# A change to a kernel

A Trainium2 kernel in raw Bass. Each change is traced through the code before it is run; then its result is given, and at the end why.

## The inputs

From the reference program:

~~~python
D_MODEL = 1024
BATCH = 1
SEQ = 512
DEPTH = 2
N_MIXERS = 3
N_A = len(range(0, DEPTH, N_MIXERS))
N_B = len(range(1, DEPTH, N_MIXERS))
N_C = len(range(2, DEPTH, N_MIXERS))
N_SUBLAYERS = 3
N_MOD = 3
CONV_WIDTH = 31
N_HEADS = 16
HEAD_DIM = D_MODEL // N_HEADS
Q_BLOCK = 128
POOL_WINDOWS = (2, 4, 8, 16)
POOL_GROUPS = len(POOL_WINDOWS)
POOL_GROUP_DIM = D_MODEL // POOL_GROUPS
D_FF = ((8 * D_MODEL // 3 + 127) // 128) * 128
EPS = 1e-6
kernel_name = "hybrid_conv_stickbreak_pool_macaron"
_drawn_inputs = setup_inputs
def setup_inputs(seed: int = 0) -> dict:
    key = jax.random.key(seed)
    ks = jax.random.split(key, 26)
    n = lambda k, shape, s: jax.random.normal(k, shape, jnp.float32) * s
    D, F, G = D_MODEL, D_FF, POOL_GROUP_DIM
    return {
        "x": n(ks[0], (BATCH, SEQ, D), 1.0),
        "c": n(ks[1], (BATCH, D), 1.0),
        "cond_w": n(ks[2], (D, D), D ** -0.5),
        "cond_b": n(ks[3], (D,), 0.02),
        "ada_w": n(ks[4], (DEPTH, D, N_SUBLAYERS * N_MOD * D), 0.1 * D ** -0.5),
        "ada_b": n(ks[5], (DEPTH, N_SUBLAYERS * N_MOD * D), 0.02),
        "norm_g": 1.0 + n(ks[6], (DEPTH, N_SUBLAYERS, D), 0.02),
        "ffn_w1": n(ks[7], (DEPTH, 2, D, F), D ** -0.5),
        "ffn_w3": n(ks[8], (DEPTH, 2, D, F), D ** -0.5),
        "ffn_w2": n(ks[9], (DEPTH, 2, F, D), F ** -0.5),
        "a_w_in": n(ks[10], (N_A, D, 2 * D), D ** -0.5),
        "a_b_in": n(ks[11], (N_A, 2 * D), 0.02),
        "a_dw": n(ks[12], (N_A, CONV_WIDTH, D), CONV_WIDTH ** -0.5),
        "a_dw_b": n(ks[13], (N_A, D), 0.02),
        "a_ln_g": 1.0 + n(ks[14], (N_A, D), 0.02),
        "a_ln_b": n(ks[15], (N_A, D), 0.02),
        "a_w_out": n(ks[16], (N_A, D, D), D ** -0.5),
        "a_b_out": n(ks[17], (N_A, D), 0.02),
        "b_w_qkv": n(ks[18], (N_B, D, 3 * D), D ** -0.5),
        "b_q_g": 1.0 + n(ks[19], (N_B, HEAD_DIM), 0.02),
        "b_k_g": 1.0 + n(ks[20], (N_B, HEAD_DIM), 0.02),
        "b_w_o": n(ks[21], (N_B, D, D), D ** -0.5),
        "p_w": n(ks[22], (N_C, POOL_GROUPS, G, G), G ** -0.5),
        "p_b": n(ks[23], (N_C, POOL_GROUPS, G), 0.02),
        "p_scale": 1.0 + n(ks[24], (N_C, D), 0.1),
    }
def setup_inputs(seed=0):
    import zlib
    import numpy as np
    out = dict(_drawn_inputs(seed))
    spreads = {}
    factors = {'cond_b': 8.0,
     'a_b_in': 4.394,
     'a_ln_g': 4.194,
     'a_ln_b': 4.71,
     'a_b_out': 2.816,
     'b_q_g': 8.0,
     'b_k_g': 22.63}
    for name, (base, spread) in spreads.items():
        noise = np.random.default_rng([zlib.crc32(name.encode()), seed]).standard_normal(out[name].shape)
        drawn = base * np.exp(spread * noise) if base else spread * noise
        out[name] = __import__('jax').numpy.asarray(drawn.astype(out[name].dtype))
    for name, factor in factors.items():
        out[name] = (out[name] * factor).astype(out[name].dtype)
    return out
~~~

## The kernel

This version passes the check below. Parts that the changes do not touch are left out, as marked.

~~~python
from contextlib import ExitStack
import numpy as np
import concourse.bass as bass
from concourse import mybir
F32 = mybir.dt.float32
F32R = mybir.dt.float32r
U32 = mybir.dt.uint32
ALU = mybir.AluOpType
ACT = mybir.ActivationFunctionType
P = 128
S = 512
D = 1024
F = 2816
KD = D // P
KF = F // P
HF = KF // 2
W = 31
PB = [5] * 6 + [6] * 2
TV = [W - 4 * b for b in PB]
PB_AT = [4 * sum(PB[:c]) for c in range(KD)]
PBM = max(PB)
PIVOT = 4
LAG = 2
CENTRED = {6: (0, 1, 2, 3, 4), 7: (5,)}
HEADS = 16
HD = D // HEADS
EPS = 1e-6
EXP_LN_SET = 6
NEG = -1.0e30
SIGNLESS = 0x7FFFFFFF
SLAB = KD * 2 * P
DOWN = HF * P
GW = 512
NFFN = 4
PIECE = [slice(512, 1280), slice(0, 512)]
QL = S + (S - P) + P + (S - 2 * P)
N_UP = [0, 50, 88, 142]
N_DOWN = [n + KF for n in N_UP]
N_CONV = N_DOWN[0] + 2 * KD
N_OUT = N_CONV + KD
N_QKV = N_DOWN[2] + 2 * KD
N_WO = N_QKV + 12
assert N_UP[1] == N_OUT + 4 and N_UP[2] == N_DOWN[1] + 2 * KD and N_UP[3] == N_WO + 4
VEC = {}
# ... lines 45 to 49 left out
NVEC = _at
START = [0, 1, 4, 5, 2, 3]
START_AT = [(0, 1), (2, 3), (4, 5), (6, 7), (8, 9), (0, 1)]
START_USE = [1, 1, 1, 1, 1, 2]
STEP0 = 1
Q_FFN = [6, 20, 31]
Q_BODIES = [11, 11, 7, 0]
Q_DOWN = 17
ENTRY = {0: 0, 1: 1, 3: 2, 4: 3, 5: 4, 6: 5}
FIRST = {0: N_UP[0], 1: N_CONV, 3: N_UP[1], 4: N_UP[2], 5: N_QKV, 6: N_UP[3]}
FFN_ENTRY = [0, 3, 4, 6]
MODS = {0: (0, 0), 1: (0, 1), 3: (0, 2), 4: (1, 0), 5: (1, 1), 6: (1, 2)}
def trunk(nc, x_in, up_in, down_in, mix_in, ada_in, vec_in, dw_in, dwb_in, con_in, ind_in, sel_in, out):
    ctx = ExitStack()
    with ctx:
        def sb(name, shape, dt=F32):
            return ctx.enter_context(nc.sbuf_tensor(name, shape, dt))
        def sem(name):
            return ctx.enter_context(nc.semaphore(name))
        x = sb("x", [P, KD, S])
        with nc.sbuf_tensor("stk0", [P, 6, S], F32R) as stk0:
            pass
        act_tmp = sb("act_tmp", [P, 2, S])
        with nc.sbuf_tensor("sq_tmp", [P, 2, S], F32) as sq_tmp:
            pass
        parts = sb("parts", [P, 2, S], F32R)
        ss = sb("ss", [P, S])
# ... lines 77 to 97 left out
        with ExitStack() as scope:
            def ov(name, shape, dt=F32):
                return scope.enter_context(nc.sbuf_tensor(name, shape, dt))
# ... lines 101 to 152 left out
        K_HI, K_LO, Q_HI, Q_LO = range(4)
        ps = ctx.enter_context(nc.psum_tensor("ps", [P, 8, S], F32))
# ... lines 155 to 176 left out
        lo_done = sem("lo_done")
# ... lines 178 to 185 left out
        ss_step = sem("ss_step")
# ... lines 187 to 191 left out
        stat_done = sem("stat_done")
# ... lines 193 to 209 left out
        fac_kept = sem("fac_kept")
        u0_done = sem("u0_done")
# ... lines 212 to 262 left out
        def vcol(name, i, n=1):
            return vec[:, VEC[name] + i:VEC[name] + i + n]
        def mod(layer, sub, which, i=0, n=KD):
            at = ((layer * 3 + sub) * 3 + which) * KD + i
            return mods[:, at:at + n]
        def f32(ap):
            return ap.bitcast(F32)
        def z_of(t, p):
            base = 3 * S * (t % 2)
            return zps[:, base + PIECE[p].start:base + PIECE[p].stop]
        def spread_bank(b):
            return down_ps[b % 2] if b < KD or b >= 14 else ps[:, 6 + b % 2, :]
        def restack(queue, c, groups):
            queue.wait_ge(u_done, c + 1)
            if c >= 3:
                queue.wait_ge(tapp_done, c - 2)
            n = S + PB[c] - 1
            for g in groups:
                for j in range(4):
                    at = TV[c] + PB[c] * j
                    queue.dma_start(u_blk[32 * j:32 * j + 32, c % 3, g, 0:n],
                                    u[32 * g:32 * g + 32, c % 2, at:at + n]).then_inc(ublk_s[c % 2], 16)
        def h_parts(m):
            return 4 * m + (4 if m > 2 else 0)
        def h_odd_parts(m):
            return 4 * m - (4 if m > 2 else 0)
        def ss_steps(m):
            return 6 * m
        def entry(m):
            return (e_hi, e_lo) if m in (3, 6) else (h_hi, h_lo)
        shift_acc = act_tmp[:, 1, 0:2 * P]
        bias_ps = ps[:, 7, 16:18]
        c_wide, e_wide = (ada_acc[:, 32 * KD * i:32 * KD * (i + 1)].rearrange("p (k r) -> p k r", r=32) for i in range(2))
        def wide(ap):
            return ap.rearrange("p (k r) -> p k r", r=1).broadcast_to((P, KD, 32))
        def bias_steps(m):
            return ENTRY[m] + 1 + (2 if m else 0)
        def qk_square(c):
            return (sq_tmp if c % 4 >= 2 else sq_qk)[:, c % 2, :]
        def t_buf(c):
            return (sq_tmp if c % 4 >= 2 else act_tmp)[:, c % 2, :]
        @block.sync
        def _(sp):
            def load(n, src, cols=SLAB):
                if n >= 2:
                    sp.wait_ge(lo_done, n - 1)
                sp.dma_start(raw[n % 2][:, 0:cols], src).then_inc(raw_s[n % 2], 16)
            def load_ada(a):
                sp.wait_ge(ada_step, 4 * a + (STEP0 - 48))
                sp.dma_start(ada_raw[:, :, :].rearrange("p k n -> p (k n)"), ada_in[a, :, :]).then_inc(ada_s, 16)
            def up_loads(j, i, ada):
                for s in range(2):
                    sp.wait_ge(lo_done, N_UP[j] + 2 * i + s + 1)
                    sp.dma_start(raw[s][:, :], up_in[KF * j + 2 * i + 2 + s, :, :]).then_inc(raw_s[s], 16)
                    if ada:
                        load_ada(2 * (Q_FFN[j] + i) + s)
# ... lines 319 to 340 left out
            def load_group(n):
                for s in range(2):
                    b, a = START_AT[n][s], 2 * START[n] + s
                    if START_USE[n] == 2:
                        sp.wait_ge(ada_sum, 1)
                    sp.dma_start(stage[b][:, :, :].rearrange("p k n -> p (k n)"), ada_in[a, :, :]).then_inc(stage_s[b], 16)
# ... lines 347 to 407 left out
            for s in range(2):
                load(N_UP[3] + s, up_in[3 * KF + s, :, :])
            ffn_loads(3)
            for d in range(KD):
                sp.wait_ge(x_done, 5 * KD + d + 1)
                sp.dma_start(out[:, d, :], x[:, d, :]).then_inc(out_s, 16)
            sp.wait_ge(out_s, 16 * KD)
        @block.gpsimd
        def _(pool):
            pool.memset(eps_col, EPS).then_inc(ones_done, 1)
            pool.memset(ones[:, :], 1.0).then_inc(ones_done, 1)
            def squares(m, c):
                if c == 0 or c == KD - 1:
                    return
                pool.wait_ge(sq_done, KD * m + c + 1)
                if c > 1:
                    pool.wait_ge(ss_step, ss_steps(m) + c - 1)
                a = sq_tmp[:, 0, :] if c == 1 else ss[:, :]
                pool.tensor_tensor(ss[:, :], a, sq_tmp[:, c % 2, :], ALU.add).then_inc(ss_step, 1)
            def h_odds(m):
                for c in range(1, KD, 2):
                    pool.wait_ge(hhi_done, KD * m + c + 1)
                    pool.tensor_tensor(h_lo[:, c, :], t_buf(c), f32(h_hi[:, c, :]), ALU.subtract) \
                        .then_inc(h_odd_done, 1)
# ... lines 432 to 435 left out
            def v_add(c):
                pool.wait_ge(v_done, c + 1)
                if c > 1:
                    pool.wait_ge(vsum_step, c - 1)
                if c == PIVOT:
                    pool.wait_ge(pivot_done, 1)
                a = v[:, 0, :] if c == 1 else v_sum[:, :]
                pool.tensor_tensor(v_sum[:, :], a, v[:, c, :], ALU.add).then_inc(vsum_step, 1)
            pool.wait_ge(eye_done, 4)
            pool.wait_ge(dw_s, 32)
            def tap_matrices(c):
                if c >= 2:
                    pool.wait_ge(tapp_done, c - 1)
                n = 4 * PB[c]
                pool.tensor_tensor(
                    taps_w[:, c % 2, 0:n * 32].rearrange("p (t m) -> p t m", t=n),
                    eye_blk[:, :].rearrange("p (t m) -> p t m", t=1).broadcast_to((P, n, 32)),
                    dw_blk[:, PB_AT[c]:PB_AT[c] + n].rearrange("p (t m) -> p t m", m=1).broadcast_to((P, n, 32)),
                    ALU.mult).then_inc(tapw_done, 1)
            def distance_add(c):
                pool.wait_ge(sq_done, KD * 2 + c + 1)
                if c > 1:
                    pool.wait_ge(ss_step, ss_steps(2) + c - 1)
                a = prod[:, 0, :] if c == 1 else ss[:, :]
                pool.tensor_tensor(ss[:, :], a, prod[:, c, :], ALU.add).then_inc(ss_step, 1)
            tap_matrices(0)
            for c in range(KD):
# ... lines 463 to 477 left out
            def split_low(c):
                for k in range(2):
                    pool.wait_ge(qkhi_done, 2 * c + k + 1)
                    pool.tensor_tensor(parted[:, (K_LO, Q_LO)[k], :], qk[:, (KD + c, c)[k], :],
                                       f32(parted[:, (K_HI, Q_HI)[k], :]), ALU.subtract).then_inc(qklo_done, 1)
# ... lines 483 to 488 left out
        def _(act):
            def hi(n, cols=SLAB):
                act.wait_ge(raw_s[n % 2], 16 * (n // 2 + 1))
                if n >= 2:
                    act.wait_ge(slab_done, n - 1)
                act.activation(wsp[n % 2][:, 0, 0:cols], raw[n % 2][:, 0:cols], ACT.Copy).then_inc(hi_done, 1)
            def square(m, c, src, ready, value):
                act.wait_ge(ready, value)
                if c >= 2:
                    act.wait_ge(ss_step, ss_steps(m) + max(1, c - 2))
                act.activation(sq_tmp[:, c % 2, :], src, ACT.Square).then_inc(sq_done, 1)
            def table():
                act.wait_ge(ones_done, 2)
                act.activation(st[:, 20:21], ones[:, 0:1], ACT.Sqrt)
            def root(m):
                if m == 2:
                    act.wait_ge(vec_step, 4 * m + 1)
                    act.activation(st[:, 4:8], st[:, 0:4], ACT.Sqrt).then_inc(sqrt_done, 1)
                    return
                act.wait_ge(stat_done, m + 1)
                act.activation(st[:, 4:8], row[:, 0:4], ACT.Sqrt, bias=eps_col, scale=1.0 / D) \
                    .then_inc(sqrt_done, 1)
            def entry_high(m, c):
                if c == 0:
                    act.wait_ge(gs_done, (m if m < 2 else m - 1) + 1)
                act.activation(entry(m)[0][:, c, :], x[:, c, :], ACT.Copy, scale=gs[:, c:c + 1]).then_inc(ehi_done, 1)
            def h_his(m, layer, sub):
                for c in range(KD):
                    act.wait_ge(t_done, KD * m + c + 1)
                    if entry(m)[0] is h_hi:
                        if c < KD - 1:
                            act.wait_ge(e_used, (KD - 1) * ENTRY[m] + c + 1)
                        else:
                            act.wait_ge(slab_done, FIRST[m] + 1)
                    shift = mod(layer, sub, 0, c, 1)
                    if c % 2:
                        act.activation(t_buf(c), t_buf(c), ACT.Identity, bias=shift).then_inc(hsum_done, 1)
                        act.wait_ge(hsum_done, h_odd_parts(m) + c // 2 + 1)
                        act.activation(h_hi[:, c, :], t_buf(c), ACT.Copy).then_inc(hhi_done, 1)
                    else:
                        act.activation(h_hi[:, c, :], t_buf(c), ACT.Identity, bias=shift).then_inc(hhi_done, 1)
                    if m == 0 and c == 3:
                        hi(N_UP[0] + 2)
            def up_step(j, i, s, split=True, first=None, turn=None):
                n = N_UP[j] + 2 * i + s
                tmp = act_tmp[:, s, :]
                if first is not None:
                    tmp = up_tmp[0]
                    act.wait_ge(u0_done, 2 * ENTRY[first] + 1)
                    act.wait_ge(bias_done, bias_steps(first))
                    act.activation(tmp, tmp, ACT.Silu, bias=b0[:, 0:1]).then_inc(silu_done, 1)
                else:
                    act.wait_ge(slab_done, n + 1)
                    act.activation(tmp, pair[s][0], ACT.Silu).then_inc(silu_done, 1)
                act.wait_ge(g_full, KF * j + 2 * i + (s if turn is None else turn) + 1)
                act.activation(g_hi[:, 2 * i + s, :], tmp, ACT.Copy).then_inc(ghi_done, 1)
                if split:
                    act.wait_ge(raw_s[s], 16 * (N_UP[j] // 2 + 2) + 16 * i)
                    act.activation(wsp[s][:, 0, :], raw[s][:, :], ACT.Copy).then_inc(hi_done, 1)
            def ffn(j, m, nxt, last=False):
                nb = Q_BODIES[j]
                if j == 0:
                    up_step(0, 0, 1, turn=0)
                    up_step(0, 0, 0, split=False, first=0, turn=1)
                else:
                    for s in range(2):
                        up_step(j, 0, s, first=FFN_ENTRY[j] if s == 0 else None)
                with act.Fori(1, 10) as i:
                    for s in range(2):
                        up_step(j, i, s)
                for s in range(2):
                    up_step(j, 10, s, split=False)
                    hi(N_DOWN[j] + s, DOWN)
                if not last:
                    table()
                for d in range(KD):
                    if d < KD - 1:
                        hi(N_DOWN[j] + 2 * d + 2, DOWN)
                        hi(N_DOWN[j] + 2 * d + 3, DOWN)
                    elif not last:
                        hi(nxt)
# ... lines 570 to 595 left out
            def distance(c):
                act.wait_ge(cen_done, c + 1)
                act.activation(prod[:, c, :], prod[:, c, :], ACT.Square).then_inc(sq_done, 1)
            hi(N_CONV + 2)
            for c in range(KD):
                if c == 0:
                    act.wait_ge(u0_done, 2 * ENTRY[1] + 1)
                    act.wait_ge(bias_done, bias_steps(1))
                    act.activation(prod[:, 0, :], prod[:, 0, :], ACT.Sigmoid, bias=b0[:, 1:2]).then_inc(sig_done, 1)
# ... lines 605 to 630 left out
            def out_steps(n0, m, nxt):
                for i in range(4):
                    if i < 2:
                        hi(n0 + i + 2)
                    elif i == 2:
                        hi(nxt)
                    for d in (2 * i, 2 * i + 1):
                        square(m, d, x[:, d, :], x_done, KD * (m - 2) + d + 1)
                        entry_high(m, d)
                hi(nxt + 1)
# ... lines 641 to 650 left out
            def y_root(g):
                act.wait_ge(yv_done, g + 1)
                act.activation(y[:, 1, :], y[:, 0, :], ACT.Sqrt).then_inc(ysq_done, 1)
# ... lines 654 to 672 left out
            def o_high(c):
                act.wait_ge(av_done, c + 1)
                act.activation(h_hi[:, c, :], ps[:, 6 + c % 2, :], ACT.Copy).then_inc(ohi_done, 1)
            def weights(t, p):
                act.wait_ge(cum_done, 2 * t + p + 1)
                if t >= 4 and p == 0:
                    act.wait_ge(av_done, t // 2 - 1)
                act.activation(a_f[:, t % 4, PIECE[p]], z_of(t, p), ACT.Exp).then_inc(a_done, 1)
# ... lines 681 to 712 left out
        def _(dve):
            def lo(n, cols=SLAB):
                dve.wait_ge(hi_done, n + 1)
                dve.tensor_tensor(wsp[n % 2][:, 1, 0:cols], raw[n % 2][:, 0:cols], f32(wsp[n % 2][:, 0, 0:cols]), ALU.subtract) \
                    .then_inc(lo_done, 1)
            def ada_half(q, s, buf, acc):
                for k in range(4):
                    a = 8 * q + (STEP0 - 48) + 4 * s + k
                    w = e_col[:, 4 * s + k:4 * s + k + 1]
                    if s == 0 and k == 0:
                        dve.tensor_scalar(acc, buf[:, k, :], w, None, ALU.mult).then_inc(ada_step, 1)
                    else:
                        dve.wait_ge(ada_step, a)
                        dve.scalar_tensor_tensor(out=acc, in0=buf[:, k, :], scalar=w, in1=acc, op0=ALU.mult,
                                                 op1=ALU.add).then_inc(ada_step, 1)
            def ada_take(q, n=None):
                n = q if n is None else n
                dve.wait_ge(ada_sum, n + 1)
                if isinstance(q, int) and q < 2:
                    dst, b = e_pre[:, 4 * q:4 * q + 4], vcol("cond_b", 4 * q, 4)
                else:
                    dst = mods[:, :].rearrange("p (g n) -> p g n", n=4)[:, q - 2, :]
                    b = vcol("ada_b", 0, 144).rearrange("p (g n) -> p g n", n=4)[:, q - 2, :]
                dve.transpose(ada_t, ps[:, 7, 0:P]).then_inc(ada_col, 1)
                dve.wait_ge(ada_col, n + 1)
                dve.tensor_tensor(dst, ada_t.rearrange("p (n r) -> p n r", n=4)[:, :, 0], b, ALU.add).then_inc(mod_done, 1)
            def start_take(n):
                ada_take(START[n], n)
            def centre(c):
                dve.scalar_tensor_tensor(out=v[:, c, :], in0=mean_row, scalar=-1.0 / D, in1=v[:, c, :], op0=ALU.mult,
                                         op1=ALU.add).then_inc(vc_done, 1)
            def factor(m):
                vv, sd, y0, y1 = st[:, 0:4], st[:, 4:8], st[:, 8:12], st[:, 16:20]
                if m == 2:
                    dve.wait_ge(stat_done, m + 1)
                    dve.wait_ge(off_step, 3)
                    dve.scalar_tensor_tensor(out=vv, in0=ln_sq, scalar=1.0 / D, in1=off_sq, op0=ALU.mult,
# ... lines 750 to 775 left out
            def gains(m, layer, sub):
                dve.wait_ge(mod_done, 2 + 18 * layer + 6 * sub + 4 if m else 4)
                dve.scalar_tensor_tensor(out=gs[:, :], in0=mod(layer, sub, 1), scalar=1.0,
                                         in1=vcol("norm_g", (3 * layer + sub) * KD, KD), op0=ALU.add,
                                         op1=ALU.mult).then_inc(gs_done, 1)
            def entry_low(m, c):
                dve.wait_ge(ehi_done, KD * ENTRY[m] + c + 1)
                e = entry(m)
                dve.scalar_tensor_tensor(out=e[1][:, c, :], in0=x[:, c, :], scalar=gs[:, c:c + 1],
                                         in1=f32(e[0][:, c, :]), op0=ALU.mult, op1=ALU.subtract).then_inc(elo_done, 1)
            def shift_sums(m):
# ... lines 787 to 792 left out
                for k in range(KD):
                    src, w = slab[:, 2 * k * P:2 * (k + 1) * P], mod(*MODS[m], 0, k, 1)
                    if k == 0:
                        dve.tensor_scalar(shift_acc, src, w, None, ALU.mult).then_inc(shift_step, 1)
                    else:
                        dve.wait_ge(shift_step, KD * ENTRY[m] + k)
                        dve.scalar_tensor_tensor(out=shift_acc, in0=src, scalar=w, in1=shift_acc, op0=ALU.mult,
                                                 op1=ALU.add).then_inc(shift_step, 1)
            def keep_bias(m):
                dve.wait_ge(bias_sum, ENTRY[m] + 1)
                if m == 1:
                    for b in range(2):
                        dve.tensor_tensor(b0[:, b:b + 1], bias_ps[:, b:b + 1], vcol("b_in", KD * b), ALU.add) \
                            .then_inc(bias_done, 1)
                    dve.drain().then_inc(bias_done, 1)
                else:
                    dve.tensor_copy(b0[:, :], bias_ps).then_inc(bias_done, 1)
            def first_factor(m, dst, src):
                if src is pair[0][0] or src is pair[0][1]:
                    dve.wait_ge(slab_done, FIRST[m] + 1)
                dve.wait_ge(fac_kept, ENTRY[m] + 1)
                return dve.tensor_tensor(dst, src, ss[:, :], ALU.mult)
            def h_lows(m, layer, sub):
# ... lines 816 to 823 left out
                for c in range(0, KD, 2):
# ... lines 825 to 837 left out
                    dve.scalar_tensor_tensor(out=h_lo[:, c, :], in0=t_buf(c), scalar=mod(layer, sub, 0, c, 1),
                                             in1=f32(h_hi[:, c, :]), op0=ALU.add, op1=ALU.subtract) \
                        .then_inc(h_done, 1)
                dve.tensor_copy(ss[:, :], row).then_inc(fac_kept, 1)
                if m == 0:
                    for b in range(2):
                        first_factor(0, up_tmp[b], pair[0][b]).then_inc(u0_done, 1)
                    lo(N_UP[0] + 2)
            def gate(layer, sub, k, factor_):
                dve.wait_ge(mod_done, 2 + 18 * layer + 6 * sub + 6)
                dve.tensor_scalar(gt[:, :], mod(layer, sub, 2), 1.0, factor_, ALU.add, ALU.mult).then_inc(gate_done, 1)
                dve.wait_ge(gate_done, k)
            def x_add(d, src):
                dve.scalar_tensor_tensor(out=x[:, d, :], in0=src, scalar=gt[:, d:d + 1], in1=x[:, d, :],
                                         op0=ALU.mult, op1=ALU.add).then_inc(x_done, 1)
            def up_step(j, i, s, ada, split=True, take=True, first=None, turn=None, between=None):
                n = N_UP[j] + 2 * i + s
                f = KF * j + 2 * i + (s if turn is None else turn)
                tmp = act_tmp[:, s, :]
                if first is not None:
                    tmp = up_tmp[0]
                    for b in range(2 if first else 0):
                        first_factor(first, up_tmp[b], pair[0][b]).then_inc(u0_done, 1)
                    dve.wait_ge(silu_done, f + 1)
                    dve.wait_ge(u0_done, 2 * ENTRY[first] + 2)
                    dve.scalar_tensor_tensor(out=tmp, in0=up_tmp[1], scalar=b0[:, 1:2], in1=tmp, op0=ALU.add,
                                             op1=ALU.mult).then_inc(g_full, 1)
                else:
                    dve.wait_ge(silu_done, f + 1)
                    dve.tensor_tensor(tmp, tmp, pair[s][1], ALU.mult).then_inc(g_full, 1)
                if between:
                    between()
                dve.wait_ge(ghi_done, f + 1)
                dve.tensor_tensor(g_lo[:, 2 * i + s, :], tmp, f32(g_hi[:, 2 * i + s, :]),
                                  ALU.subtract).then_inc(g_done, 1)
                if split:
                    dve.wait_ge(hi_done, n + 3)
                    dve.tensor_tensor(wsp[s][:, 1, :], raw[s][:, :], f32(wsp[s][:, 0, :]), ALU.subtract) \
                        .then_inc(lo_done, 1)
                elif first != 0:
                    lo(N_DOWN[j] + s, DOWN)
                if ada:
                    q = Q_FFN[j] + i
                    if s == 0 and take:
                        ada_take(q - 1)
                    dve.wait_ge(ada_s, 16 * (2 * q - 11 + s))
                    ada_half(q, s, ada_raw, ada_acc[:, :])
            def ffn(j, k, layer, sub, nxt, last=False, m=None):
                nb = Q_BODIES[j]
                if j == 0:
                    def first_half(s):
                        dve.wait_ge(ada_s, 16 * (2 * Q_FFN[0] - 11 + s))
                        ada_half(Q_FFN[0], s, ada_raw, ada_acc[:, :])
                    up_step(0, 0, 1, False, turn=0, between=lambda: first_half(0))
                    dve.wait_ge(h_odd_done, 4)
                    dve.wait_ge(g_done, 1)
                    shift_sums(0)
                    keep_bias(0)
                    first_half(1)
                    up_step(0, 0, 0, False, split=False, first=0, turn=1)
                else:
                    for s in range(2):
                        up_step(j, 0, s, bool(nb), take=False, first=FFN_ENTRY[j] if s == 0 else None)
                if nb:
                    with dve.Fori(1, min(nb, 10)) as i:
                        for s in range(2):
                            up_step(j, i, s, True)
                if nb < 10:
                    with dve.Fori(max(nb, 1), 10) as i:
                        for s in range(2):
                            up_step(j, i, s, False)
                    if nb:
                        ada_take(Q_FFN[j] + nb - 1)
                for s in range(2):
                    up_step(j, 10, s, nb == 11, split=False)
                gate(layer, sub, k, 0.5)
                if m:
# ... lines 915 to 945 left out
            def square_add(c):
                dve.wait_ge(sq_done, c + 1)
                if c > 1:
                    dve.wait_ge(ss_step, c - 1)
                a = sq_tmp[:, 0, :] if c == 1 else ss[:, :]
                dve.tensor_tensor(ss[:, :], a, sq_tmp[:, c % 2, :], ALU.add).then_inc(ss_step, 1)
            for c in range(1, 4):
                square_add(c)
# ... lines 954 to 966 left out
            def tap_steps(c, t):
                return sum(TV[:c]) - c + t - 1
            def taps(c, lo_t, hi_t):
                for t in range(lo_t, hi_t):
# ... lines 971 to 973 left out
                    if t == 0:
                        dve.tensor_scalar(dst, src, w, vcol("dw_b", c), ALU.mult, ALU.add).then_inc(tap_step, 1)
                    elif t >= 2:
                        if t == 3:
                            dve.wait_ge(tap_one, c + 1)
                        else:
                            dve.wait_ge(tap_step, tap_steps(c, max(2, t - 1)))
                        dve.scalar_tensor_tensor(out=dst, in0=src, scalar=w, in1=dst, op0=ALU.mult, op1=ALU.add) \
                            .then_inc(tap_step, 1)
            def combine(c):
                dve.wait_ge(tapp_done, c + 1)
                dve.wait_ge(vodd_done, c + 1)
                dve.tensor_tensor(v[:, c, :], v[:, c, :], down_ps[c % 2], ALU.add).then_inc(v_done, 1)
            def from_pivot(c):
                dve.wait_ge(pivot_done, 1)
                dve.wait_ge(v_done, c + 1)
                dve.scalar_tensor_tensor(out=prod[:, c, :], in0=pivot_row, scalar=-1.0 / (PIVOT * P), in1=v[:, c, :],
                                         op0=ALU.mult, op1=ALU.add).then_inc(cen_done, 1)
            first_factor(1, prod[:, 0, :], pair[0][1]).then_inc(u0_done, 1)
            first_factor(1, prod[:, 1, :], pair[0][0]).then_inc(u0_done, 1)
            for j in range(4):
                b = slice(32 * j, 32 * j + 32)
# ... lines 996 to 1002 left out
            for c in range(KD):
# ... lines 1004 to 1008 left out
                if c == 0:
                    dve.wait_ge(u0_done, 2 * ENTRY[1] + 2)
                    value, bias, gate_ = prod[:, 1, :], b0[:, 0:1], prod[:, 0, :]
                dve.scalar_tensor_tensor(out=u[:, c % 2, W - 1:], in0=value, scalar=bias, in1=gate_, op0=ALU.add,
# ... lines 1013 to 1095 left out
            def head_factors(g):
                dve.wait_ge(ind_done, 2 * (g + 1))
                dve.tensor_scalar(y[:, 0, :], ps[:, 6 + g, :], 1.0 / HD, EPS, ALU.mult, ALU.add).then_inc(yv_done, 1)
                dve.wait_ge(ysq_done, g + 1)
                dve.reciprocal(y[:, 2, :], y[:, 1, :]).then_inc(yn_step, 1)
                dve.wait_ge(yn_step, 4 * g + 1)
                dve.tensor_tensor(y[:, 3, :], y[:, 2, :], y[:, 2, :], ALU.mult).then_inc(yn_step, 1)
                dve.wait_ge(yn_step, 4 * g + 2)
                dve.scalar_tensor_tensor(out=y[:, 3, :], in0=y[:, 3, :], scalar=-0.5, in1=y[:, 0, :], op0=ALU.mult,
                                         op1=ALU.mult).then_inc(yn_step, 1)
                dve.wait_ge(yn_step, 4 * g + 3)
                dve.scalar_tensor_tensor(out=y[:, 3, :], in0=y[:, 3, :], scalar=1.5, in1=y[:, 2, :], op0=ALU.add,
                                         op1=ALU.mult).then_inc(yn_step, 1)
                dve.wait_ge(yn_step, 4 * g + 4)
                if g == 1:
                    dve.wait_ge(bc_done, KD)
                dve.tensor_copy(y_hi[:, :], y[:, 3, :]).then_inc(y_done, 1)
                dve.wait_ge(y_done, 2 * g + 1)
                dve.tensor_tensor(y_lo[:, :], y[:, 3, :], f32(y_hi[:, :]), ALU.subtract).then_inc(y_done, 1)
            def normalise(b):
                dve.wait_ge(bc_done, b + 1)
                dve.scalar_tensor_tensor(out=qk[:, b, :], in0=qk[:, b, :], scalar=vcol("qk_g", 1) if b >= KD else q_gain,
                                         in1=spread_bank(b), op0=ALU.mult, op1=ALU.mult).then_inc(qkn_done, 1)
            def split_qk(c):
                dve.wait_ge(qkn_done, KD + c + 1 if c < 2 else 2 * KD)
                if c >= 1:
                    dve.wait_ge(stk_s[(c - 1) % 2], 128 * ((c - 1) // 2 + 1))
                dve.tensor_copy(parted[:, K_HI, :], qk[:, KD + c, :]).then_inc(qkhi_done, 1)
                dve.tensor_copy(parted[:, Q_HI, :], qk[:, c, :]).then_inc(qkhi_done, 1)
            for s in range(12):
                n = N_QKV + s
                if s < 8:
                    dve.wait_ge(slab_done, n + 1)
                if s == 0:
                    for b in range(2):
                        first_factor(5, qk[:, b, :], pair[0][b]).then_inc(u0_done, 1)
                        dve.wait_ge(u0_done, 2 * ENTRY[5] + b + 1)
                        dve.tensor_scalar(qk[:, b, :], qk[:, b, :], b0[:, b:b + 1], None, ALU.add).then_inc(qk_done, 1)
                elif s < 8:
                    for b in range(2):
                        dve.tensor_copy(qk[:, 2 * s + b, :], pair[s % 2][b]).then_inc(qk_done, 1)
                if s < 11:
                    lo(n + 2)
                if s == 4:
                    head_factors(0)
                if s == 8:
                    head_factors(1)
                if s >= 5:
                    for b in range(2 * (s - 5), 2 * (s - 5) + 2):
                        normalise(b)
                if s in (9, 10):
                    split_qk(s - 9)
            def magnitude(t):
                dve.wait_ge(z_done, 2 * t + 2)
                dve.tensor_scalar(sp_abs[:, t % 2, PIECE[1]].bitcast(U32), z_of(t, 1).bitcast(U32), SIGNLESS, None,
                                  ALU.bitwise_and).then_inc(abs_done, 1)
            def softplus(t, p):
                w = sp_abs[:, t % 2, PIECE[p]]
                dve.wait_ge(ln_step, 5 * t + 2 * p + 3)
                dve.scalar_tensor_tensor(out=w, in0=z_of(t, p), scalar=0.0, in1=w, op0=ALU.max, op1=ALU.add) \
                    .then_inc(sp_done, 1)
                dve.wait_ge(sp_done, 2 * t + p + 1)
                if t >= 1:
                    dve.wait_ge(cum_done, 2 * t)
                dve.tensor_copy(sp_hi[:, PIECE[p]], w).then_inc(sphi_done, 1)
                dve.wait_ge(sphi_done, 2 * t + p + 1)
                dve.tensor_tensor(sp_lo[:, PIECE[p]], w, f32(sp_hi[:, PIECE[p]]), ALU.subtract).then_inc(splo_done, 1)
            def o_low(c):
                dve.wait_ge(ohi_done, c + 1)
                dve.tensor_tensor(h_lo[:, c, :], ps[:, 6 + c % 2, :], f32(h_hi[:, c, :]), ALU.subtract) \
                    .then_inc(o_done, 1)
# ... lines 1167 to 1198 left out
        def _(pe):
            def triple(dst, a_hi_, a_lo_, b_hi_, b_lo_, start, stop):
                pe.matmul(dst, a_hi_, b_hi_, start=start, stop=False, skip_group_check=True)
                pe.matmul(dst, a_hi_, b_lo_, start=False, stop=False, skip_group_check=True)
                return pe.matmul(dst, a_lo_, b_hi_, start=False, stop=stop, skip_group_check=True)
            def two_chunks(slot, banks, m=None, between=None, at_k=2):
                w = wsp[slot]
                for k in range(KD):
# ... lines 1207 to 1223 left out
                    for b in range(2):
                        last = pe.matmul(banks[b], w[:, 0, at[b]], h_lo[:, k, :], start=False, stop=(k == KD - 1),
                                         skip_group_check=True)
                return last
            def first_slab(m):
                hi_, lo_ = entry(m)
                w = wsp[0]
                if m in (3, 6):
                    pe.wait_ge(x_done, KD * (m - 2) + KD - 2)
                for k in range(KD):
                    if k == (2 if m else 5):
                        sums(m)
                    if k == 6 and m == 0:
                        start_group(4)
                    if k == (5 if m else 7):
                        spread(m)
                        if m:
                            bias_sums(m)
                    pe.wait_ge(ehi_done, KD * ENTRY[m] + k + 1)
                    pe.wait_ge(elo_done, KD * ENTRY[m] + k + 1)
                    for b in range(2):
                        at = slice((2 * k + b) * P, (2 * k + b + 1) * P)
                        last = triple(pair[0][b], w[:, 0, at], w[:, 1, at], hi_[:, k, :], lo_[:, k, :],
                                      k == 0, k == KD - 1)
                    if k < KD - 1:
                        last.then_inc(e_used, 1)
                return last
            def bias_sums(m):
                pe.wait_ge(shift_step, KD * (ENTRY[m] + 1))
                if m in (1, 4):
                    pe.wait_ge(mod_done, (Q_DOWN + 2 if m == 1 else Q_FFN[1] + 10) + 1)
                for b in range(2):
                    last = pe.matmul(bias_ps[:, b:b + 1], shift_acc[:, b * P:(b + 1) * P], ones[:, 0:1], start=True,
                                     stop=True, skip_group_check=True)
                last.then_inc(bias_sum, 1)
            def two_chunks_in_turn(slot, banks):
                w = wsp[slot]
                for b in range(2):
                    for k in range(KD):
                        at = slice((2 * k + b) * P, (2 * k + b + 1) * P)
                        last = triple(banks[b], w[:, 0, at], w[:, 1, at], h_hi[:, k, :], h_lo[:, k, :],
                                      k == 0, k == KD - 1)
                    last.then_inc((half_done, slab_done)[b], 1)
            def stats(m):
                sums(m)
                spread(m)
            def sums(m):
                def add(src, first, sem_):
                    for c in range(4):
                        last = pe.matmul(row[:, c:c + 1], src[:, c * P:(c + 1) * P], ones[:, 0:1],
                                         start=(first and c == 0), stop=not first, skip_group_check=True)
                    if sem_ is not None:
                        last.then_inc(sem_, 1)
                pe.wait_ge(ss_step, ss_steps(m) + 6)
                add(ss, True, None)
                pe.wait_ge(sq_done, KD * m + KD)
                add(sq_tmp[:, 1, :], False, stat_done)
            def spread(m):
                pe.wait_ge(rdiag_done, 2 * m + 1)
                pe.matmul(row, ones_r[:, :], fac_hi, start=True, stop=False)
                pe.wait_ge(rdiag_done, 2 * m + 2)
                pe.matmul(row, ones_r[:, :], fac_lo, start=False, stop=True).then_inc(row_done, 1)
            def ada_reduce(q):
                pe.wait_ge(ada_step, 8 * q + (STEP0 - 40))
                for b in range(4):
                    last = pe.matmul(ada_rows[32 * b:32 * b + 32, :, :], ones[:, 0:32],
                                     ada_acc[:, :].rearrange("p (n b r) -> p n b r", n=4, b=4)[:, :, b, :],
                                     start=True, stop=True, skip_group_check=True)
                last.then_inc(ada_sum, 1)
            def start_group(n):
                if n == 0:
                    pe.wait_ge(ada_step, 1)
                if n == 2:
                    pe.wait_ge(e_done, 1)
                if n >= 1:
                    pe.wait_ge(mod_done, n)
                for s in range(2):
                    at = START_AT[n][s]
                    pe.wait_ge(stage_s[at], 16 * START_USE[n])
                    w = stage[at][:, :, :].rearrange("p k (n b r) -> p k n b r", n=4, b=4)
                    for k in range(4):
                        for b in range(4):
                            last = pe.matmul(ada_rows[32 * b:32 * b + 32, :, :],
                                             (c_wide if n < 2 else e_wide)[:, 4 * s + k, :], w[:, k, :, b, :],
                                             start=(s == 0 and k == 0), stop=(s == 1 and k == 3), skip_group_check=True)
                last.then_inc(ada_sum, 1)
            def up_step(j, i, s, m, ada, at_k=2):
                pe.wait_ge(lo_done, N_UP[j] + 2 * i + s + 1)
                reduce_ = (lambda: ada_reduce(Q_FFN[j] + i - 1)) if ada and s == 1 else None
                two_chunks(s, pair[s], m, reduce_, at_k).then_inc(slab_done, 1)
            def ffn(j, m):
                nb = Q_BODIES[j]
                pe.wait_ge(lo_done, N_UP[j] + 1)
                first_slab(m).then_inc(slab_done, 1)
                if m == 0:
# ... lines 1319 to 1356 left out
            def conv_in(c):
                pe.wait_ge(lo_done, N_CONV + c + 1)
                if c == 2:
                    pe.wait_ge(u0_done, 2 * ENTRY[1] + 2)
                elif c > 2:
                    pe.wait_ge(u_done, c - 1)
                if c == 0:
                    first_slab(1).then_inc(slab_done, 1)
                    return
                two_chunks(c % 2, pair[c % 2], 1 if c == 1 else None, pivot if c == PIVOT + LAG else None, 6) \
                    .then_inc(slab_done, 1)
            def token_sums(dst, src, start, stop):
                for b in range(4):
                    last = pe.matmul(dst[:, b:b + 1], src[:, b * P:(b + 1) * P], ones[:, 0:1],
                                     start=(start and b == 0), stop=stop, skip_group_check=True)
                return last
            def pivot():
                pe.wait_ge(vsum_step, PIVOT - 1)
                pe.matmul(pivot_row, ones[:, :], v_sum[:, :], start=True, stop=True)
                token_sums(pivot_ps, v_sum, True, True).then_inc(pivot_done, 1)
            def conv_taps(c):
                pe.wait_ge(tapw_done, c + 1)
                pe.wait_ge(ublk_s[c % 2], 256 * (c // 2 + 1))
                if c >= 2:
                    pe.wait_ge(v_done, c - 1)
                for t in range(PB[c]):
                    for g in range(4):
                        at = (g * PB[c] + t) * 32
                        last = pe.matmul(ps[32 * g:32 * g + 32, 4 + c % 2, :], taps_w[:, c % 2, at:at + 32],
                                         u_blk[:, c % 3, g, t:t + S], start=(t == 0), stop=(t == PB[c] - 1),
                                         skip_group_check=True)
                last.then_inc(tapp_done, 1)
# ... lines 1389 to 1400 left out
            token_sums(ln_sum, v[:, KD - 1, :], False, True).then_inc(lnsum_done, 1)
            pe.wait_ge(ss_step, ss_steps(2) + 6)
            token_sums(ln_sq, ss, True, False)
            pe.wait_ge(sq_done, KD * 2 + KD)
            token_sums(ln_sq, prod[:, KD - 1, :], False, True).then_inc(stat_done, 1)
            spread(2)
            for i in range(4):
# ... lines 1408 to 1416 left out
            def head_sums(g):
                pe.wait_ge(con_s, 48)
                pe.wait_ge(qksq_done, 4 * g + 4)
                for j in range(4):
                    last = pe.matmul(ps[32 * j:32 * j + 32, 6 + g // 2, :], ind[:, (4 * g + j) % KD, :],
                                     qk_square(j), start=(g % 2 == 0), stop=(g % 2 == 1), skip_group_check=True)
                last.then_inc(ind_done, 1)
            def head_spread(b):
                pe.wait_ge(y_done, 2 * (b // KD) + 2)
                if 2 <= b < 14:
                    pe.wait_ge(qkn_done, b - 1)
                w = sel[:, b % KD, :]
                pe.matmul(spread_bank(b), w, y_hi[:, :], start=True, stop=False)
                pe.matmul(spread_bank(b), w, y_lo[:, :], start=False, stop=True).then_inc(bc_done, 1)
            for s in range(12):
                n = N_QKV + s
                pe.wait_ge(lo_done, n + 1)
                if s == 0:
                    first_slab(5).then_inc(slab_done, 1)
                elif s < 8:
                    two_chunks(s % 2, pair[s % 2], 5 if s == 1 else None).then_inc(slab_done, 1)
                else:
                    if s >= 10:
                        pe.wait_ge(vf_done, 2 * (s - 9))
                    w = wsp[s % 2]
                    for c in range(4):
                        dst = pair[s % 2][c // 2][:, 256 * (c % 2):256 * (c % 2) + 256]
# ... lines 1444 to 1455 left out
            def span(base, c, q0):
                return slice(base + at_key[c] + q0 - P * c, base + at_key[c] + S - P * c)
# ... lines 1458 to 1481 left out
            def suffix(t, p):
                base = 3 * S * (t % 2)
                blocks = ((1, 2, 3), (0,))[p]
                for part in (sp_hi, sp_lo):
                    pe.wait_ge(sphi_done if part is sp_hi else splo_done, 2 * t + p + 1)
                    for c in blocks:
                        for later in range(c, 4):
                            last = pe.matmul(zps[:, span(base, c, P * later)],
                                             con[:, 2 if later == c else 3, :],
                                             part[:, span(0, later, P * later)],
                                             start=False, stop=(part is sp_lo), skip_group_check=True)
                last.then_inc(cum_done, 1)
            def values(c2):
                pe.wait_ge(a_done, 4 * c2 + 4)
                if c2 >= 2:
                    pe.wait_ge(o_done, c2 - 1)
                for c in range(4):
                    for half in range(2):
                        cols = slice(P * c2 + HD * half, P * c2 + HD * (half + 1))
                        last = pe.matmul(ps[HD * half:HD * half + HD, 6 + c2 % 2, P * c:S], v_f[:, c, cols],
                                         a_f[:, (2 * c2 + half) % 4, span(0, c, P * c)], start=(c == 0), stop=(c == 3),
                                         skip_group_check=True)
                last.then_inc(av_done, 1)
            def keep_clock(n):
                pe.wait_ge(qkn_done, 2 * KD - 2)
                for _ in range(n):
                    pe.matmul(ps[:, 7, :], con[:, 0, :], con[:, :, :].rearrange("p c n -> p (c n)"), start=True,
                              stop=True, skip_group_check=True)
# ... lines 1510 to 1539 left out
def kernel(**inputs):
# ... lines 1541 to 1543 left out
    def cols(v):
        return np.ascontiguousarray(v.reshape(-1, P).T)
    def slabs(w, rows, width):
        w = w.reshape(-1, w.shape[-2] // (rows * P), rows, P, w.shape[-1] // width, width)
        return w.transpose(0, 4, 1, 3, 2, 5).reshape(-1, P, rows * width)
# ... lines 1549 to 1575 left out
    for name, v in (("x_t", x_t), ("up", up), ("down", down), ("mix", mix), ("ada", ada), ("vec", vec), ("dw", dw), ("dw_blk", dw_blk),
# ... lines 1577 to 1579 left out
        args.append(nc.dram_tensor(name + "_d", v.shape, F32, kind="ExternalInput").ap())
    out = nc.dram_tensor("out_t", (P, KD, S), F32, kind="ExternalOutput").ap()
# ... lines 1582 to 1586 left out
~~~

## The check

Each version is built for the chip and then run in the instruction-level simulator with its race detector on. The run must end, and the outputs must be finite and agree with the reference within bounds. A version can fail by a data race, a semaphore race, a deadlock, NaN or inf, wrong values, a read of memory that it has not written, or a refusal by the build. The simulator fills memory that was never written with NaN and refuses most reads of bytes that still belong to an earlier tile. The race detector takes semaphore waits and drains, with what follows from them, as order. Queue order serves between TensorE's matmuls and transposes, except in the row-tile case below; on another engine it does not order a compute instruction's write after an earlier compute instruction's read, whatever the distance. It also counts as data races, when nothing orders them, two engines on one PSUM bank and 32-partition quadrant, reads included; two matmuls from different row tiles of one tiling mode into one bank and quadrant; and two Pool instructions in which different Q7 cores both read or both write the same 16 partitions, the cores being counted from each operand's start partition. A wait on an engine's compute instruction covers its earlier compute instructions. Most reads of SBUF or PSUM bytes last written under another tensor's name are refused, padding included.

## Change 1, to the kernel above

~~~diff
--- before.py
+++ after.py
@@ -287,7 +287,7 @@
         def h_odd_parts(m):
             return 4 * m - (4 if m > 2 else 0)
         def ss_steps(m):
-            return 6 * m
+            return 6 * m + (m > 1) + max(0, m - 3)
         def entry(m):
             return (e_hi, e_lo) if m in (3, 6) else (h_hi, h_lo)
         shift_acc = act_tmp[:, 1, 0:2 * P]
@@ -417,7 +417,7 @@
             pool.memset(eps_col, EPS).then_inc(ones_done, 1)
             pool.memset(ones[:, :], 1.0).then_inc(ones_done, 1)
             def squares(m, c):
-                if c == 0 or c == KD - 1:
+                if c == 0:
                     return
                 pool.wait_ge(sq_done, KD * m + c + 1)
                 if c > 1:
@@ -527,8 +527,8 @@
                         act.activation(h_hi[:, c, :], t_buf(c), ACT.Copy).then_inc(hhi_done, 1)
                     else:
                         act.activation(h_hi[:, c, :], t_buf(c), ACT.Identity, bias=shift).then_inc(hhi_done, 1)
-                    if m == 0 and c == 3:
-                        hi(N_UP[0] + 2)
+                    if m in FFN_ENTRY and c == 3:
+                        hi(FIRST[m] + 2)
             def up_step(j, i, s, split=True, first=None, turn=None):
                 n = N_UP[j] + 2 * i + s
                 tmp = act_tmp[:, s, :]
@@ -552,7 +552,7 @@
                     up_step(0, 0, 0, split=False, first=0, turn=1)
                 else:
                     for s in range(2):
-                        up_step(j, 0, s, first=FFN_ENTRY[j] if s == 0 else None)
+                        up_step(j, 0, s, split=s > 0, first=FFN_ENTRY[j] if s == 0 else None)
                 with act.Fori(1, 10) as i:
                     for s in range(2):
                         up_step(j, i, s)
@@ -858,6 +858,8 @@
                     tmp = up_tmp[0]
                     for b in range(2 if first else 0):
                         first_factor(first, up_tmp[b], pair[0][b]).then_inc(u0_done, 1)
+                    if first:
+                        lo(n + 2)
                     dve.wait_ge(silu_done, f + 1)
                     dve.wait_ge(u0_done, 2 * ENTRY[first] + 2)
                     dve.scalar_tensor_tensor(out=tmp, in0=up_tmp[1], scalar=b0[:, 1:2], in1=tmp, op0=ALU.add,
@@ -874,7 +876,7 @@
                     dve.wait_ge(hi_done, n + 3)
                     dve.tensor_tensor(wsp[s][:, 1, :], raw[s][:, :], f32(wsp[s][:, 0, :]), ALU.subtract) \
                         .then_inc(lo_done, 1)
-                elif first != 0:
+                elif first is None:
                     lo(N_DOWN[j] + s, DOWN)
                 if ada:
                     q = Q_FFN[j] + i
@@ -897,7 +899,7 @@
                     up_step(0, 0, 0, False, split=False, first=0, turn=1)
                 else:
                     for s in range(2):
-                        up_step(j, 0, s, bool(nb), take=False, first=FFN_ENTRY[j] if s == 0 else None)
+                        up_step(j, 0, s, bool(nb), split=s > 0, take=False, first=FFN_ENTRY[j] if s == 0 else None)
                 if nb:
                     with dve.Fori(1, min(nb, 10)) as i:
                         for s in range(2):
@@ -1127,6 +1129,7 @@
                 if s < 8:
                     dve.wait_ge(slab_done, n + 1)
                 if s == 0:
+                    lo(n + 2)
                     for b in range(2):
                         first_factor(5, qk[:, b, :], pair[0][b]).then_inc(u0_done, 1)
                         dve.wait_ge(u0_done, 2 * ENTRY[5] + b + 1)
@@ -1134,7 +1137,7 @@
                 elif s < 8:
                     for b in range(2):
                         dve.tensor_copy(qk[:, 2 * s + b, :], pair[s % 2][b]).then_inc(qk_done, 1)
-                if s < 11:
+                if 0 < s < 11:
                     lo(n + 2)
                 if s == 4:
                     head_factors(0)
@@ -1231,7 +1234,7 @@
                 if m in (3, 6):
                     pe.wait_ge(x_done, KD * (m - 2) + KD - 2)
                 for k in range(KD):
-                    if k == (2 if m else 5):
+                    if k == (3 if m else 5):
                         sums(m)
                     if k == 6 and m == 0:
                         start_group(4)
@@ -1268,16 +1271,20 @@
                 sums(m)
                 spread(m)
             def sums(m):
-                def add(src, first, sem_):
+                def add(src, first, stop, sem_):
                     for c in range(4):
                         last = pe.matmul(row[:, c:c + 1], src[:, c * P:(c + 1) * P], ones[:, 0:1],
-                                         start=(first and c == 0), stop=not first, skip_group_check=True)
+                                         start=(first and c == 0), stop=stop, skip_group_check=True)
                     if sem_ is not None:
                         last.then_inc(sem_, 1)
+                if m:
+                    pe.wait_ge(ss_step, ss_steps(m) + 7)
+                    add(ss, True, True, stat_done)
+                    return
                 pe.wait_ge(ss_step, ss_steps(m) + 6)
-                add(ss, True, None)
+                add(ss, True, False, None)
                 pe.wait_ge(sq_done, KD * m + KD)
-                add(sq_tmp[:, 1, :], False, stat_done)
+                add(sq_tmp[:, 1, :], False, True, stat_done)
             def spread(m):
                 pe.wait_ge(rdiag_done, 2 * m + 1)
                 pe.matmul(row, ones_r[:, :], fac_hi, start=True, stop=False)
~~~

### Trace

1. The diff, hunk by hunk.
- `ss_steps`: base counts for `ss_step`, now 0, 6, 13, 19, 26, 33, 40 for m = 0 to 6.
- `squares`: Pool also adds c = 7, so `sq_tmp[:, 1, :]` goes into `ss`.
- `h_his`: ACT runs `hi(FIRST[m] + 2)` after c = 3 for m = 0, 3, 4, 6, into `wsp[0][:, 0]`.
- ACT `ffn`: the first `up_step` has split off.
- DVE `up_step`: `lo(n + 2)` after the two `first_factor` calls; the `elif` becomes `first is None`; DVE `ffn` passes `split=s > 0`.
- DVE QKV loop: at s = 0, `lo(n + 2)` moves ahead of the `first_factor` calls; the later one is skipped at s = 0.
- `first_slab`: `sums(m)` moves from k = 2 to k = 3 for m other than 0.
- `sums`: for m other than 0, one pass over `ss` after step 7, with `stat_done` on it.

2. Do the `ss_step` bases agree with the producers? m = 1 adds c = 1..7, seven steps, 6 to 13. m = 2 uses `distance_add`; its printed consumer waits `ss_steps(2) + 6` = 19, the base of m = 3. m = 3 gives 26, m = 4 gives 33, m = 5 gives 40. m = 0 keeps six (0 to 6), provided that the calls, which are left out, stop at c = 6; the remaining `ss_steps(m) + 6` path for m = 0 is consistent with that. The numbers agree with what is printed.

3. Is the seventh add ordered? Pool waits `sq_done` at KD·m + 8 and `ss_step` at base + 6, then reads `ss` and `sq_tmp[:, 1, :]`. PE waits base + 7 before reading `ss`, and `stat_done` follows. ACT's `root` waits `stat_done`, and the t buffers, which write `sq_tmp` later, and `tensor_copy(ss, row)`, which writes `ss` later, come behind the row that depends on it. The reuse is ordered through PE.

4. Is `row[:, 0:4]` still right with one pass? c = 0 starts and clears the bits of the bank over all four quadrants; c = 1, 2, 3 do not start, find clear bits and overwrite, as the Trainium skill's PSUM page says. Each column is a sum over 128 partitions of the complete `ss`. The values hold.

5. Does k = 3 for `sums` stall anything? PE goes through k = 0, 1, 2 on `ehi_done` and `elo_done`, then waits for all squares, on which it also waited before through `sq_done` at KD·m + KD. The one new link is Pool's seventh add, which needs only ACT and earlier Pool work. `spread` is still at k = 5, after the sums. No cycle appears in the printed lines.

6. Can ACT's `hi(FIRST[m] + 2)` hang or overwrite? For m = 3, n = 52: `raw_s[0]` must reach 16·27, and SP's `up_loads(j, 0, ...)` loads it after `lo_done` reaches 51. The other wait is `slab_done` at 51, the end of `first_slab(3)`. That needs `spread(3)` and `bias_sums(3)`. ACT already waits on it at c = 7 for m = 4. Where `shift_sums(3)` runs is left out, so a cycle through it cannot be read off. The WAR on `wsp[0][:, 0]` is closed by `act.wait_ge(slab_done, n - 1)`.

7. DVE `up_step` with `first` = 3: `first_factor` reads `pair[0][0]` and `pair[0][1]`, then `lo(52)` increments `lo_done` to 53. PE's next writer of `pair[0]` waits `lo_done` at N_UP + 3 = 53. The wait on `lo` covers the two earlier reads on the same engine, so those banks are safe. Counts: ACT and DVE both drop the split at s = 0 and each does slab 52 once elsewhere; s = 1 still does 53. At i = 10, `first is None` keeps the DOWN loads; for j = 0, `first=0` is still excluded. This place closes.

8. The QKV loop has the opposite order. New code at s = 0: `dve.wait_ge(slab_done, n + 1)`, `lo(n + 2)`, then for b = 0, 1 `first_factor(5, qk[:, b, :], pair[0][b])`, which reads the PSUM banks of `pair[0]`. What stops PE from rewriting them? The next writer is PE at s = 2: `pe.wait_ge(lo_done, n + 1)` with n = N_QKV + 2, so `lo_done` at N_QKV + 3, then `two_chunks(0, pair[0], None)`. The increment to N_QKV + 3 is precisely the `lo(N_QKV + 2)` that now precedes the reads.

9. Before the change the order was `first_factor` b = 0, b = 1, the bias adds, then `lo(n + 2)`; the `lo_done` wait therefore covered the reads. Now it covers only what is ahead of `lo`: the `slab_done` wait and `h_lows`. Is there another guard? The conv path has one, `if c == 2: pe.wait_ge(u0_done, 2 * ENTRY[1] + 2)`, but the QKV loop prints no wait on `u0_done` or `qk_done` for s = 2. PE's s = 1 slab uses `pair[1]`, and its waits with m = 5 concern h; part of `two_chunks` is left out, yet at s = 2 it is called with m `None` and no `between`.

10. Middle trips: s = 2 on DVE still does `tensor_copy` from `pair[0]` and then `lo(n + 2)`, so PE at s = 4 waits behind the reads. s = 1 and s = 3 likewise. Only the s = 0 to s = 2 pair lost its order. At s = 11 no `lo` runs, as before; the lo count from s = 0 to 10 stays eleven.

11. Could the early `lo` hang instead? It waits `hi_done` at N_QKV + 3; ACT's `hi(N_QKV + 2)` needs `slab_done` at N_QKV + 1, already met. ACT's lines around it are left out; if that `hi` sat behind a wait on `qk_done`, there would be a cycle, but nothing printed shows that.

12. The forecast: the operands stay legal, and the sums and FFN entries trace through. The QKV entry leaves DVE's reads of both `pair[0]` banks and PE's s = 2 matmul writes to the same banks and quadrants with no order between them. In time PE's s = 1 slab may keep them apart, but the detector takes only waits and drains across engines. It should report a data race on PSUM there; a hang through the lines left out is the lesser possibility.

Verdict before the run: it fails with a data race (chance of passing: 9 in 100).

### Result

The version failed with a data race.

~~~text
PsumBankConflict: PSUM bank conflict (core 0): PE WRITE(ps) and the earlier DVE READ(ps) both use PSUM bank 0, partitions 0-31, and nothing orders them: the earlier instruction is DVE instruction #1006 and engine PE is only synchronized with DVE instructions through #1005.
Prior Instruction I-4040 : DVE TensorTensor wait:S[fac_kept]>=5 out=[dt.float32@qk_set:[[8192, 128], [1, 512]]] in=[dt.float32@ps_set:[[4096, 128], [1, 512]], dt.float32@ss_set:[[512, 128], [1, 512]]] op=AluOpType.mult  update:S[u0_done]++1
Current Instruction I-7427 :  PE Matmult wait:S[lo_done]>=129 out=[dt.float32@ps_set:[[4096, 128], [1, 512]]] in=[dt.float32r@h_hi_set:[[4096, 128], [1, 512]], dt.float32r@w0_set:[[4096, 128], [1, 128]]] start_tensor_calc=True stop_tensor_calc=False tile_size=(128, 128) tile_position=(0, 0) 
~~~

## Trying a fix

Steps 8 and 9 found this fault. I-4040 (DVE #1006, `fac_kept` >= 5) is `first_factor(5, ...)`; I-7427's `lo_done` >= 129 is PE at s = 2, since N_QKV = 126. PE needs a `u0_done` wait of 10, like `conv_in`'s, keeping the early `lo`.

~~~diff
--- before.py
+++ after.py
@@ -1442,4 +1442,6 @@
                     first_slab(5).then_inc(slab_done, 1)
                 elif s < 8:
+                    if s == 2:
+                        pe.wait_ge(u0_done, 2 * ENTRY[5] + 2)
                     two_chunks(s % 2, pair[s % 2], 5 if s == 1 else None).then_inc(slab_done, 1)
                 else:
~~~

Entries 0, 1, 3, 4 and 5 each add two to `u0_done`, so 10 covers both reads of `pair[0]` before PE writes it. DVE reaches them with `fac_kept` already due from `h_lows` and needs nothing of PE's s = 2 slab, so no cycle appears. The FFN entries read before their `lo`. The remaining risk is a second fault in the last FFN entry or in a left-out line, which the first report could have hidden. Chance of passing: 88 in 100.

The patched version passed the check.

The pass confirms that the `u0_done` wait orders both reads of `pair[0]` before PE's rewrite; the patched version was not run on a chip. It cures the fault and keeps the early `lo`. It gives up PE writing the s = 2 slab before those reads complete, which any cure that leaves that slab in the same banks must. Placing `lo` after both `first_factor` calls, as the FFN entries do, would also serve but take back part of the hunk. No hunk was tested alone.

## Why change 1 failed

The rule, from the task's check: two engines on one PSUM bank and quadrant need an order between them, and a wait covers only the instructions up to the one that increments. In the passing kernel the s = 0 `lo` stood after both reads on DVE, so PE's `lo_done` wait covered them too.

On a chip nothing orders these accesses either. The Trainium skill's PSUM page says that a TensorE write beside a VectorE read on one bank and quadrant raises `PSUM_COLLISION` and spoils the read; a late read could also find overwritten data. How often the timing would meet is not run.

The trace in hindsight. The forecast was right. Steps 8 and 9 decided it, and their conclusions hold: the one finds the `lo` moved ahead of the reads, the other finds no second guard printed for s = 2. Step 9 misstates the old order on one point: in the loop each bias add follows its own `first_factor` call, though both reads still came before `lo`. Steps 2, 6, 9 and 11 rested in part on left-out lines. The pass of the patched version, which adds one wait, settles for the simulator the doubts about a hang through `shift_sums` (step 6) or ACT's `hi` order (step 11), and the `ss_step` counts of step 2.

To carry over. When an instruction that increments a semaphore is moved ahead of other accesses on its engine, check whether another engine's wait on that semaphore was what ordered those accesses before its own, and look for another order that still covers them. A wait on the accesses serves, and for accesses of compute instructions so does a wait on a later compute instruction of their engine.
